# A change to a kernel

A Trainium2 kernel in raw Bass. Each change is traced through the code before it is run; then its result is given, and at the end why.

## The inputs

From the reference program:

~~~python
D_MODEL = 1024
BATCH = 1
SEQ = 256
DEPTH = 2
GRID_W = 64
CTX_LEN = 256
N_MIXERS = 3
CHUNK = 64
EPS = 1e-6
ALPHA = (2 * DEPTH) ** 0.25
BETA = (8 * DEPTH) ** -0.25
M_INNER = 2 * D_MODEL
M_HEADS = 4
M_DV = M_INNER // M_HEADS
M_DQK = M_DV // 2
M_CONV = 3
A_HEADS = 8
A_QLORA = 384
A_KVLORA = 256
A_DNOPE = 128
A_DROPE = 64
A_DV = 128
ROPE_BASE = 10000.0
Q_BLOCK = 128
G_HEADS = 4
G_DK = D_MODEL // (2 * G_HEADS)
G_DV = D_MODEL // G_HEADS
G_RANK = 16
G_TAU = 16.0
FFN_DIM = 2816
FFN_CONV = 3
D_MIX = D_MODEL
N_MIXERS_2 = 4
GROUP_W = D_MIX // N_MIXERS_2
N_PARTS = 10
D_IN = N_PARTS * GROUP_W
CONV_A_K = 31
DIFF_HEADS = 4
DIFF_DQK = GROUP_W // (2 * DIFF_HEADS)
DIFF_DV = 2 * DIFF_DQK
ROPE_HALF = DIFF_DQK // 2
CHUNK_2 = 128
SG_GROUPS = 4
SG_DIM = GROUP_W // SG_GROUPS
CONV_D_K = 3
D_FF = 4 * D_MODEL
_drawn_inputs = setup_inputs
def setup_inputs(seed=0):
    out = dict(first_inputs(seed))
    for name, value in second_inputs(seed + 1).items():
        if name != "x":
            out[name + "_2"] = value
    return out
def setup_inputs(seed=0):
    import zlib
    import numpy as np
    out = dict(_drawn_inputs(seed))
    spreads = {}
    factors = {'ada_b': 3.916,
     'ffn_conv_b': 8.0,
     'm_conv_b': 6.625,
     'm_norm_g': 8.0,
     'a_w_dq': 8.0,
     'a_q_norm': 8.0,
     'a_w_uq': 8.0,
     'a_w_dkv': 4.399,
     'a_kv_norm': 8.0,
     'a_w_ukv': 3.143,
     'a_w_out': 4.073,
     'conv_a_b_2': 8.0,
     'ln_a_g_2': 7.239,
     'ln_a_b_2': 64.0,
     'lam_q1_2': 3.938,
     'lam_k1_2': 5.672,
     'lam_q2_2': 8.0,
     'lam_k2_2': 8.0,
     'subln_g_2': 7.194,
     'sg_ln_g_2': 7.737,
     'sg_ln_b_2': 64.0,
     'sg_b_2': 7.562,
     'norm2_g_2': 3.477}
    for name, (base, spread) in spreads.items():
        noise = np.random.default_rng([zlib.crc32(name.encode()), seed]).standard_normal(out[name].shape)
        drawn = base * np.exp(spread * noise) if base else spread * noise
        out[name] = jnp.asarray(drawn.astype(out[name].dtype))
    for name, factor in factors.items():
        out[name] = (out[name] * factor).astype(out[name].dtype)
    return out
~~~

## The kernel

This version passes the check below. Parts that the changes do not touch are left out, as marked.

~~~python
import math
from contextlib import ExitStack
import numpy as np
import concourse.bass as bass
from concourse import mybir
F32 = mybir.dt.float32
F32R = mybir.dt.float32r
ALU = mybir.AluOpType
ACT = mybir.ActivationFunctionType
AX_X = mybir.AxisListType.X
P = 128
D = 1024
DT = D // P
CTX = 256
T = 512
LAT = slice(CTX, T)
# ... lines 17 to 19 left out
FFN_T = 22
MLA_H = 8
RING = 4
BANKS = 4
UNIT = 1024
# ... lines 25 to 28 left out
ADA_RING = 2
MLA_SCALE = 192 ** -0.5
DIFF_SCALE = 32 ** -0.5
ADA_PACE = {"og": (1, 1), "up": (0, 1), "v": (1, 1), "qk": (1, 1), "mo": (1, 1), "f1": (0, 1), "z0": (0, 1), "z1": (0, 1),
            "g0out0": (1, 1), "f0out0": (1, 1), "dq": (0, 1), "uqn": (0, 1),
            "uqr": (0, 1), "aout": (0, 1), "ukv": (1, 1), "g0out1": (1, 1)}
FRONT = {"f0in0": 2, "dkv": 1, "dkr": 1, "wo0": 2, "wo1": 2}
OUTER = 6
def halves(full):
    return [(slice(0, CTX), 1), (LAT, 0)] if full else [(LAT, 0)]
def rng(full):
    return slice(0, T) if full else LAT
# ... lines 41 to 49 left out
        self.order = order or range(row0, row0 + k_tiles)
        self.chunks = [list(range(k, min(k + self.kc, k_tiles))) for k in range(0, k_tiles, self.kc)]
        self.nch = len(self.chunks)
        self.tpg = 4 if token_major else self.width // P
        self.n_tiles = self.tpg * len(groups)
Z_TILES = ((2, 0), (2, 1), (0, 0), (1, 0), (0, 1), (1, 1), (6, 0), (6, 1), (7, 0), (7, 1), (8, 0), (8, 1), (9, 0), (9, 1),
           (5, 0), (5, 1))
# ... lines 57 to 62 stand in the diff
    return [(h, blocks) for h in range(4) for blocks in ([(0, 1)] if full else []) + [(2,), (3,)]]
def conv_taps():
    first = [(k, 0) for k in range(12)]
    both = [(k, j) for i in range(19) for k, j in ((i, 1), (12 + i, 0))]
    return first + both + [(k, 1) for k in range(19, 31)]
def plan():
    g256 = lambda n, at=0: [span(at + i * 256, width=256) for i in range(n)]
# ... lines 70 to 84 left out
    out += [Linear("dkv", "a_w_dkv", 8, [span(0, width=256)]),
# ... lines 86 to 93 left out
            Linear("aout", "a_w_out", 8, g256(4), full=False, freed_by="dve")]
# ... lines 95 to 166 left out
def two_stacks(nc, A):
    with ExitStack() as ctx:
# ... lines 169 to 171 left out
        def sem(name):
            if name not in sems:
                sems[name] = ctx.enter_context(nc.semaphore(name))
            return sems[name]
# ... lines 176 to 183 left out
        ident = sb("ident", [P, P])
# ... lines 185 to 187 left out
        small = sb("small", [P, 64])
# ... lines 189 to 193 left out
        X = xv[:, 0:8 * T].rearrange("p (t n) -> p t n", n=T)
        TMP = xv[:, 8 * T:16 * T].rearrange("p (t n) -> p t n", n=T)
# ... lines 196 to 235 left out
        with ExitStack() as st:
            vec2 = sb("vec2", [P, NV2], F32, st)
            h_hi = sb("h_hi", [P, 8, T], F32R, st)
            h_lo = sb("h_lo", [P, 8, T], F32R, st)
# ... lines 240 to 242 left out
            with ExitStack() as inner:
                ckv = sb("ckv", [P, 2, T], F32, inner)
# ... lines 245 to 249 left out
                qn = sb("qn", [P, 8, CTX], F32, inner)
                qr = sb("qr", [P, 4, CTX], F32, inner)
                kn = sb("kn", [P, 8, T], F32, inner)
                kr = sb("kr", [P, T], F32, inner)
                vm = sb("vm", [P, 4, D], F32, inner)
# ... lines 255 to 264 left out
                probs = sb("probs", [P, 2, 2, T], F32, inner)
                probs_t = sb("probs_t", [P, 4, T], F32, inner)
                drope = sb("drope", [P, 2, CTX], F32, inner)
                drot = sb("drot", [P, 2, P], F32, inner)
        PS = ctx.enter_context(nc.psum_tensor("PS", [P, 8, T], F32))
        block = ctx.enter_context(nc.Block())
        def w_slot(u):
# ... lines 272 to 279 stand in the diff
                               ("bg", small[0:4, 0:4]), ("lam", small[0:32, 56:64])):
                sp.dma_start(tile, A[name]).then_inc(sem("consts_in"), 16)
            sp.dma_start(cond_row, A["crow"][0:1, :]).then_inc(sem("crow_in0"), 16)
            for i in (4, 0, 5, 1, 6, 2, 7, 3):
                dst = (xv[:] if i < 4 else qk[:].rearrange("p t n -> p (t n)"))[:, (i % 4) * 2 * UNIT:(i % 4 + 1) * 2 * UNIT]
                sp.dma_start(dst, A["ada0"][i]).then_inc(sem(f"ada0_in{i}"), 16)
            ada_out = 0
            for u in range(len(UNITS)):
# ... lines 288 to 294 left out
                while ada_out < len(ADA_MACS) and (ada_out < ADA_RING or ADA_MACS[ada_out - ADA_RING][0] + RING - 1 <= u):
                    if ada_out >= ADA_RING:
                        sp.wait_ge(sem("ada_mac"), ada_steps(ada_out - ADA_RING + 1))
                    slot = ada_out % ADA_RING
                    sp.dma_start(ada_ring[:, slot, :], A["ada"][ada_out]).then_inc(sem(f"ada_in{slot}"), 16)
# ... lines 300 to 302 left out
        def _(pool):
            pool.wait_ge(sem("h_lo"), 8)
# ... lines 305 to 335 left out
            pool.wait_ge(sem("h_lo"), 8 * 3)
            pool.dma_start(X[:, :, 0:CTX], A["ctx2"]).then_inc(sem("ctx2_in"), 16)
            for l in range(2):
                pool.wait_ge(sem("tile_done"), LIN[f"kv{l}"].t0)
                for name, dst, src in (("drope", drope, A["drope"]), ("drot", drot, A["drot"]), ("sgw", sgw, A["sgw"][l])):
                    pool.dma_start(dst[:], src).then_inc(sem("mix_in"), 16)
# ... lines 342 to 345 left out
            pool.dma_start(A["out"], X[:, :, LAT]).then_inc(sem("out_done"), 16)
        @block.tensor
        def _(pe):
# ... lines 349 to 365 left out
            def linear(name, hi, lo, ready=(), each=None, behind=None, between=None):
# ... lines 367 to 370 left out
                for g in range(FRONT.get(name, 0), len(ph.groups)):
                    for c, ks in enumerate(ph.chunks):
# ... lines 373 to 375 left out
                        for m in range(ph.tpg):
# ... lines 377 to 380 left out
                            for kk, k in enumerate(ks):
                                if each and g == 0 and m == 0:
                                    pe.wait_ge(sem(each[0]), each[1] + k + 1)
# ... lines 384 to 404 left out
            def front(names, hi, lo, each):
# ... lines 406 to 423 left out
                for k in range(OUTER):
                    pe.wait_ge(sem(each[0]), each[1] + k + 1)
                    for ph, g, m in parts:
                        products(ph, g, m, k)
                for ph, g, m in parts:
                    for k in range(OUTER, 8):
                        if (ph, g, m) == parts[0]:
                            pe.wait_ge(sem(each[0]), each[1] + k + 1)
# ... lines 432 to 445 left out
            def residual_product(name, hi, lo, full, mean, **more):
                r = rng(full)
                if mean:
                    n, width = nln[0], T if full else CTX
                    def first_sum(g):
                        if g == 1:
                            pe.wait_ge(sem("tiles_added"), nacc[0] + 1)
                            pe.matmul(PS[:, 4, r], ones[:], MEAN[:, r], start=True, stop=True).then_inc(sem("shift_sum"), 1)
                    linear(name, hi, lo, behind=first_sum, **more)
                    nln[0] += 1
                    nacc[0] += 7
                    nsq[0] += 8
                    pe.wait_ge(sem("tiles_added"), nacc[0])
                    pe.matmul(PS[:, 4, r], ones[:], MEAN[:, r], start=True, stop=False)
                    pe.wait_ge(sem("var"), ncall[0])
                    ncall[0] += 1
                    pe.wait_ge(sem("sq_used"), nsq[0] - 1)
                    pe.matmul(PS[:, 5, r], ones[:], RSTD[:, r], start=True, stop=False)
                    pe.wait_ge(sem("free_dve"), LIN[name].free0 + 8)
                    pe.matmul(PS[:, 4, r], ones[:], X[:, 7, r], start=False, stop=True).then_inc(sem("xsum"), 1)
                    pe.wait_ge(sem("sq_made"), nsq[0])
                    pe.matmul(PS[:, 5, r], ones[:], SQ(nsq[0] - 1)[:, 0:width], start=False, stop=True).then_inc(sem("sq_used"), 1)
                else:
                    linear(name, hi, lo, **more)
                    pe.wait_ge(sem("var"), ncall[0])
                    ncall[0] += 1
                    nsq[0] += 8
                    pe.wait_ge(sem("sq_used"), nsq[0])
                    pe.matmul(PS[:, 5, r], ones[:], RSTD[:, r], start=True, stop=True).then_inc(sem("xsum"), 1)
                if name != "g1out1":
                    keep_busy(({True: 14, False: 8} if mean else {True: 14, False: 7})[full])
# ... lines 477 to 534 left out
            def head_scores(h):
# ... lines 536 to 538 left out
                for b in range(4):
                    if h:
                        pe.wait_ge(sem("pv_used"), 4 * h - 4 + (1, 1, 2, 3)[b])
                    bank, cols = score_span(b)
# ... lines 543 to 546 left out
            def turn_weights(h):
                for b in range(4):
# ... lines 549 to 553 left out
                    for s in range(2 if b < 2 else 4):
                        bank, at = ((4, 5, 3, 3)[s], b * P if s < 2 else (s - 2) * CTX + (b - 2) * P)
# ... lines 556 to 566 left out
            def turn_heads(h, banks):
# ... lines 568 to 570 left out
                for e in range(4):
                    if e == 3 and h < NH - 1:
                        pe.wait_ge(sem("wraw"), 8 * (h + 2))
                    for b in range(4):
                        mm = pe.transpose(PS[:, banks[e], b * P:(b + 1) * P], gated(h, b)[:, e * P:(e + 1) * P], ident[:])
# ... lines 576 to 592 left out
            residual_product("mout", *heads, True, True, ready=[("pv_used", 14)], each=("hs_lo", 0), between=behind_mout)
            def feed_forward(tag, full, n_h):
                mean, n = tag[0] == "f", 11 if tag[0] == "f" else 16
                if f"{tag}in0" in FRONT:
                    front((f"{tag}in0",), *hx(full), ("h_lo", 8 * n_h))
                    linear(f"{tag}in0", *hx(full))
                else:
                    linear(f"{tag}in0", *hx(full), each=("h_lo", 8 * n_h))
                linear(f"{tag}out0", *hid(full), each=("hid_lo", hid0[tag]))
                linear(f"{tag}in1", *hx(full))
                residual_product(f"{tag}out1", *hid(full), full, mean, each=("hid_lo", hid0[tag] + n))
            feed_forward("f0", True, 1)
            hl = (lambda k: h_hi[:, k, LAT], lambda k: h_lo[:, k, LAT])
            front(("dkv", "dkr"), *hx(True), ("h_lo", 16))
            sum_squares(2, 5, slice(0, T), ones[:], T)
            linear("dq", *hl)
            ckv_x = (lambda k: ckv_hi[:, k, :], lambda k: ckv_lo[:, k, :])
            sum_squares(3, 5, slice(0, CTX), ones[:], CTX)
            linear("ukn", *ckv_x, ready=[("c_lo", 2)])
            linear("ukv", *ckv_x)
            linear("uqn", lambda k: cq_hi[:, k, :], lambda k: cq_lo[:, k, :], ready=[("c_lo", 5)])
            linear("uqr", lambda k: cq_hi[:, k, :], lambda k: cq_lo[:, k, :])
            pe.wait_ge(sem("free_act"), LIN["uqr"].free0 + LIN["uqr"].n_tiles)
            pe.wait_ge(sem("arope_in"), 32)
            for i in range(5):
                src = kr[:, LAT] if i == 4 else qr[:, i, :]
                pe.matmul(PS[:, 4 + i // 2, (i % 2) * CTX:(i % 2 + 1) * CTX], arot[:], src, start=True, stop=True)\
                    .then_inc(sem("rot"), 1)
# ... lines 621 to 631 stand in the diff
                if h > 1:
# ... lines 633 to 655 stand in the diff
                full = l == 0
                if l == 0:
                    pe.wait_ge(sem("var"), ncall[0])
                    pe.matmul(PS[:, 5, 0:CTX], ones[:], RSTD[:, 0:CTX], start=True, stop=True)
                    sum_squares(8, 5, LAT, ones[:], CTX)
                    keep_busy(12)
                linear(f"kv{l}", *hx(True), each=("h_lo", 8 * (4 + 2 * l)))
# ... lines 663 to 688 left out
                def rotation_product(bank, part, i):
                    pe.matmul(PS[:, bank, part * CTX:(part + 1) * CTX], drot[:, 0, :], z[:, i, LAT], start=True, stop=True)\
                        .then_inc(sem("rot"), 1)
                def keys_and_values():
                    pe.wait_ge(sem("free_act"), zp.free0)
                    pe.wait_ge(sem("lam_prod"), l + 1)
                    pe.matmul(PS[:, 6, 0:2], ones[0:32, :], small[0:32, 48:50], start=True, stop=True).then_inc(sem("lam_mm"), 1)
# ... lines 696 to 698 left out
                    for t in range(4):
                        for j in range(2):
                            at = (t % 2) * CTX + j * P
                            mm = pe.transpose(PS[:, 4 + t // 2, at:at + P], z[:, 8 + j, t * P:(t + 1) * P], ident[:])
# ... lines 703 to 722 left out
                def scores(i):
# ... lines 724 to 728 left out
                    pe.wait_ge(sem("att_e"), base + i)
# ... lines 730 to 735 left out
                    mm.then_inc(sem("att_s"), 1)
# ... lines 737 to 747 left out
                def values(h):
# ... lines 749 to 755 left out
                    mm.then_inc(sem("att_o"), 1)
# ... lines 757 to 830 left out
        def _(act):
            nsplit, nsq, nsd, chain = [0], [0], [0], [0]
            def split_to(n):
                while nsplit[0] < min(n, len(UNITS)):
# ... lines 835 to 839 left out
                    act.activation(w_hi[:, s, 0:w], raw[:, s, 0:w], ACT.Copy).then_inc(sem("w_hi"), 1)
# ... lines 841 to 849 left out
            def square(ap, width, bias=0.0):
                if nsq[0] >= 2:
                    act.wait_ge(sem("sq_used"), nsq[0] - 1)
                act.activation(SQ(nsq[0])[:, 0:width], ap, ACT.Square, bias=bias).then_inc(sem("sq_made"), 1)
                nsq[0] += 1
            def root(ap, bank, cols, count, xsum=None):
# ... lines 856 to 860 left out
                act.activation(ap, PS[:, bank, cols], ACT.Ln, scale=1.0 / count, bias=eps[:]).then_inc(sem("var"), 1)
                act.wait_ge(sem("var"), nsd[0])
                act.activation(ap, ap, ACT.Exp, scale=-0.5).then_inc(sem("rstd"), 1)
# ... lines 864 to 871 left out
            for half in range(2):
                act.wait_ge(sem("shift_mm"), half + 1)
                act.activation(shift_row[:, half * T:(half + 1) * T], PS[0:2, 4 + half, :], ACT.Copy).then_inc(sem("shift_row"), 1)
# ... lines 875 to 877 left out
                act.activation(h0_hi[:, t, :], MT[:, t, :], ACT.Copy).then_inc(sem("h_hi"), 1)
# ... lines 879 to 889 left out
            def up(i, t):
                act.wait_ge(sem("tile_done"), t + 1)
                act.activation(m_hi[:, i, :], PS[:, t % BANKS, :], ACT.Copy).then_inc(sem("up_hi"), 1)
# ... lines 893 to 897 left out
            def values(i, t):
# ... lines 899 to 902 left out
                act.activation(V[:, s, g * T:(g + 1) * T], PS[:, t % BANKS, :], ACT.Copy).then_inc(sem("free_act"), 1)
            phase("v", values)
            act.wait_ge(sem("gate_w_in"), 16)
            act.activation(gate_hi[:], gate_w[:], ACT.Copy).then_inc(sem("gate_whi"), 1)
            ph = LIN["qk"]
            for i in range(16):
                act.activation(m_hi[:, i, :], qk[:, i, :], ACT.Copy).then_inc(sem("xc_hi"), 1)
                if i % 4 == 3:
                    split_to(ph.u0 + LEAD + i // 4 + 1)
            def q_or_k(i, t):
# ... lines 913 to 917 left out
                if i == 5:
                    act.wait_ge(sem("gate_neg"), 1)
                    act.activation(gates[:, 4:6, :], gates[:, 4:6, :], ACT.Exp).then_inc(sem("gate_exp"), 1)
                    act.wait_ge(sem("gate_exp"), 1)
                    act.activation(gates[:, 4:6, :], gates[:, 4:6, :], ACT.Ln, bias=1.0).then_inc(sem("gate_ln"), 1)
                if i == 11:
                    act.wait_ge(sem("gate_g"), 1)
                    for d in range(2):
                        act.activation(rows[32 * d:32 * d + 4, :], gates[:, d, :], ACT.Copy).then_inc(sem("rows"), 1)
                if i == 13:
                    act.wait_ge(sem("gcol_t"), 1)
                    act.activation(wgt[:, 3872:3904], PS[:, 4, 32:64], ACT.Exp, scale=-1.0).then_inc(sem("floor"), 1)
# ... lines 930 to 950 left out
            def head_squares(h):
                for b in range(4):
# ... lines 953 to 955 left out
                    act.activation(WD[:, 0, (b % 3) * T:(b % 3 + 1) * T], gated(h, b), ACT.Square, accum_out=hsq[:, b:b + 1]).then_inc(sem("hsq"), 1)
                act.wait_ge(sem("hvar"), h + 1)
                act.activation(hrs, hrs, ACT.Sqrt).then_inc(sem("hsd"), 1)
            def head_norm(h):
                act.wait_ge(sem("hrs"), h + 1)
                for b in range(4):
                    act.activation(gated(h, b), gated(h, b), ACT.Identity, scale=hrs[:, b:b + 1]).then_inc(sem("hs_norm"), 1)
            def head_hi(h, banks):
                for e in range(4):
# ... lines 965 to 967 left out
                    act.activation(hs_hi(i), PS[:, banks[e], :], ACT.Identity, scale=vec1[:, g:g + 1]).then_inc(sem("hs_hi"), 1)
            og = LIN["og"]
            for h in range(NH):
# ... lines 971 to 978 left out
                for b in range(4):
                    lo, hi = w_span(b)
                    act.activation(WD[:, 0, lo:hi], WD[:, 0, lo:hi], ACT.Identity, scale=inv[:, 0, b:b + 1]).then_inc(sem("wscale"), 1)
# ... lines 982 to 985 left out
                for s in range(3):
                    act.activation(WD[:, 1, s * T:(s + 1) * T], PS[:, (4, 5, 3)[s], :], ACT.Copy).then_inc(sem("wt"), 1)
# ... lines 988 to 995 left out
            def centred(name, full, n, following=None):
# ... lines 997 to 1008 left out
                act.activation(TMP[:, 1, r], PS[:, 4, r], ACT.Square, scale=1.0 / D).then_inc(sem("d2"), 1)
# ... lines 1010 to 1013 left out
                act.activation(RSTD[:, r], RSTD[:, r], ACT.Ln, bias=eps[:]).then_inc(sem("var"), 1)
                act.wait_ge(sem("var"), nsd[0])
                act.activation(RSTD[:, r], RSTD[:, r], ACT.Exp, scale=-0.5).then_inc(sem("rstd"), 1)
            def h_tiles(n_h, full, chunk, par, following=None):
                for t in range(8):
# ... lines 1019 to 1021 left out
                    for i, (c, v) in enumerate(halves(full)):
                        ins = act.activation(h_hi[:, t, c], TMP[:, t % 4, c], ACT.Identity,
                                             bias=mod[:, par, 8 * chunk + t, v:v + 1])
                    ins.then_inc(sem("h_hi"), 1)
# ... lines 1026 to 1030 left out
            def residual_bias(n, t, cols, bias):
                act.wait_ge(sem("xn"), 8 * n + t + 1)
                act.activation(X[:, t, cols], X[:, t, cols], ACT.Identity, bias=bias).then_inc(sem("xb"), 1)
            def conv_ffn(tag, full, n):
                r = rng(full)
                for half in range(2):
                    ph = LIN[f"{tag}in{half}"]
                    split_to(ph.u0 + ph.nch + LEAD)
                    for f in range(11):
                        act.wait_ge(sem("free_dve"), ph.free0 + 2 * f + 1)
                        act.activation(TMP[:, 2 + f % 2, r], TMP[:, f % 2, r], ACT.Silu).then_inc(sem("sg"), 1)
                        split_to(ph.u0 + (f + 2) * ph.nch + LEAD)
                        act.wait_ge(sem("free_dve"), ph.free0 + 2 * f + 2)
                        act.activation(hid_hi[:, f, r], TMP[:, 4 + f % 2, r], ACT.Copy).then_inc(sem("hid_hi"), 1)
# ... lines 1045 to 1050 left out
            def mlp(tag, full):
                r = rng(full)
                for half in range(2):
                    ph = LIN[f"{tag}in{half}"]
                    base = hid0[tag] + 16 * half
                    def hi(i):
                        act.wait_ge(sem("prod"), base - 44 + i + 1)
                        act.activation(hid_hi[:, i, r], TMP[:, 4 + i % 2, r], ACT.Copy).then_inc(sem("hid_hi"), 1)
                    def relu(i, t):
# ... lines 1060 to 1062 left out
                        act.activation(TMP[:, i % 2, r], PS[:, t % BANKS, r], ACT.Relu).then_inc(sem("free_act"), 1)
# ... lines 1064 to 1074 left out
            for t in range(8):
                residual_bias(1, t, LAT, small[:, 32 + t:33 + t])
            def copy_to(aps, full=True):
                def evacuate(i, t):
                    act.wait_ge(sem("tile_done"), t + 1)
                    act.activation(aps(i), PS[:, t % BANKS, rng(full)], ACT.Copy).then_inc(sem("free_act"), 1)
                return evacuate
            phase("dkv", copy_to(lambda i: ckv[:, i, :]))
            for t in range(2):
                act.wait_ge(sem("free_act"), LIN["dkv"].free0 + t + 1)
                square(ckv[:, t, :], T)
            def c_hi(i):
                act.wait_ge(sem("c_made"), i + 1)
                dst, src = (ckv_hi[:, i, :], ckv[:, i, :]) if i < 2 else (cq_hi[:, i - 2, :], cq[:, i - 2, :])
                act.activation(dst, src, ACT.Copy).then_inc(sem("c_hi"), 1)
            phase("dkr", copy_to(lambda i: kr[:, :]))
# ... lines 1091 to 1096 left out
                square(cq[:, t, :], CTX)
            phase("ukn", copy_to(lambda i: kn[:, i, :]))
            root(MEAN[:, 0:CTX], 5, slice(0, CTX), 3 * P)
            for i in (2, 3, 4):
                c_hi(i)
            phase("ukv", copy_to(lambda i: vm[:, i % 4, (i // 4) * T:(i // 4 + 1) * T]))
            phase("uqn", copy_to(lambda i: qn[:, i, :], False))
# ... lines 1104 to 1112 stand in the diff
                act.wait_ge(sem("att_o"), h + 1)
                act.activation(h_hi[:, h, LAT], PS[:, 2 + h % 2, 0:CTX], ACT.Copy).then_inc(sem("o_hi"), 1)
# ... lines 1115 to 1132 stand in the diff
            centred("f1out1", False, 3)
            for t in range(8):
                act.wait_ge(sem("xn"), 24 + t + 1)
                square(X[:, t, LAT], CTX, vec1[:, V1["ln_b"] + 24 + t:V1["ln_b"] + 25 + t])
            def squares_behind(name, full):
                ph, r = LIN[name], rng(full)
                for g in range(5):
# ... lines 1140 to 1148 left out
            for l in range(2):
# ... lines 1150 to 1157 left out
                def probs_copy(i):
                    h, blocks = slots[i]
                    act.wait_ge(sem("att_t"), base + i + 1)
                    if h:
                        act.wait_ge(sem("att_o"), att0 + h)
                    nb = len(blocks)
                    act.activation(probs_t[:, 0:4 // nb, blocks[0] * P:(blocks[0] + nb) * P],
                                   PS[:, 7, :].rearrange("p (s q) -> p s q", q=nb * P), ACT.Copy).then_inc(sem("att_pt"), 1)
                def exponentials(i):
                    h, blocks = slots[i]
                    c = 8 + 16 * (i % 2)
                    act.wait_ge(sem("att_nb"), base + i + 1)
                    for x in range(len(blocks)):
                        for j in range(2):
                            e, cols = len(blocks) * j + x, slice(x * CTX, x * CTX + T // len(blocks))
                            ins = act.activation(probs[:, i % 2, j, cols], PS[:, 2 + j, cols], ACT.Exp, bias=small[:, c + 4 + e:c + 5 + e], scale=DIFF_SCALE,
                                                 accum_out=small[:, c + 8 + e:c + 9 + e])
                    ins.then_inc(sem("att_e"), 1)
# ... lines 1176 to 1183 left out
                def root_ln(ap, bank, count):
                    act.wait_ge(sem("sq_used"), nsq_after[nsd[0]])
                    nsd[0] += 1
                    act.activation(ap, PS[:, bank, r], ACT.Ln, scale=1.0 / count, bias=eps[:]).then_inc(sem("var"), 1)
                def root_exp(ap, k):
                    act.wait_ge(sem("var"), k)
                    act.activation(ap, ap, ACT.Exp, scale=-0.5).then_inc(sem("rstd"), 1)
                def y_hi(p):
# ... lines 1192 to 1195 left out
                    act.activation(h_hi[:, Y_ORDER[p], r], TMP[:, p % 4, r], ACT.Copy).then_inc(sem("y_hi"), 1)
                for i in range(16):
# ... lines 1198 to 1200 left out
                    act.activation(z[:, 2 * part + j, r], PS[:, i % 2, r], ACT.Copy).then_inc(sem("free_act"), 1)
# ... lines 1202 to 1208 left out
                    if i == 0:
# ... lines 1210 to 1214 left out
                        act.activation(small[:, 50:52], PS[:, 6, 0:2], ACT.Exp).then_inc(sem("lam_exp"), 1)
# ... lines 1216 to 1270 left out
                for j in range(2):
# ... lines 1272 to 1274 left out
                    act.activation(TMP[:, (5 + j) % 4, r], conv[:, j, r], ACT.Silu, bias=vec2[:, b:b + 1],
                                   scale=vec2[:, g:g + 1]).then_inc(sem("conv_y"), 1)
# ... lines 1277 to 1285 left out
        def _(dve):
# ... lines 1287 to 1312 left out
            def chained():
                chain[0] += 1
                return chain[0]
# ... lines 1316 to 1327 left out
            def mean(count, cols):
                nmean[0] += 1
                dve.wait_ge(sem("xsum"), nmean[0])
                dve.tensor_scalar(MEAN[:, cols], PS[:, 4, cols], 1.0 / count, None, ALU.mult).then_inc(sem("dve_chain"), 1)
                dve.wait_ge(sem("dve_chain"), chained())
            def modulation(layer, lo, hi, nv=2, gains=()):
# ... lines 1334 to 1343 left out
                bias = vec[:, at + lo:at + hi].rearrange("p (m v) -> p m v", v=1).broadcast_to([P, hi - lo, nv])
                dve.tensor_tensor(mod[:, par, lo:hi, 0:nv], sums, bias, ALU.add).then_inc(sem("mod_read"), 1)
                nmod[0] += 1
                dve.wait_ge(sem("mod_read"), nmod[0])
                for chunk in (1, 4):
                    if lo <= 8 * chunk < hi:
                        scale = mod[:, par, 8 * chunk:8 * chunk + 8, 0:nv]
                        dve.tensor_scalar(scale, scale, 1.0, None, ALU.add).then_inc(sem("dve_chain"), 1)
                        dve.wait_ge(sem("dve_chain"), chained())
# ... lines 1353 to 1355 left out
                            dve.tensor_tensor(scale, scale, gain, ALU.mult).then_inc(sem("dve_chain"), 1)
                            dve.wait_ge(sem("dve_chain"), chained())
            def affine(par, chunk, col, nv):
                scale, shift = (mod[:, par, 8 * c:8 * c + 8, 0:nv] for c in (chunk + 1, chunk))
                gain, bias = (vec1[:, V1[name] + col:V1[name] + col + 8] for name in ("ln_g", "ln_b"))
# ... lines 1361 to 1364 left out
                    dve.tensor_tensor(out, a, b, op).then_inc(sem("dve_chain"), 1)
                    dve.wait_ge(sem("dve_chain"), chained())
                for at, v in ((24, gain), (32, bias)):
                    dve.tensor_scalar(small[:, at:at + 8], v, ALPHA, None, ALU.mult).then_inc(sem("dve_chain"), 1)
                    dve.wait_ge(sem("dve_chain"), chained())
# ... lines 1370 to 1384 left out
                dve.wait_ge(sem("h_hi"), t + 1)
                dve.tensor_tensor(h0_lo[:, t, :], MT[:, t, :], h0_hi[:, t, :].bitcast(F32), ALU.subtract)\
                    .then_inc(sem("h_lo"), 1)
# ... lines 1388 to 1407 left out
                    dve.tensor_scalar(dst, src, taps[1], bias, ALU.mult, ALU.add).then_inc(sem("dve_chain"), 1)
                    dve.wait_ge(sem("dve_chain"), chained())
                else:
                    dve.tensor_scalar(dst, src, taps[1], None, ALU.mult).then_inc(sem("dve_chain"), 1)
                    dve.wait_ge(sem("dve_chain"), chained())
                dve.scalar_tensor_tensor(out=d[:, :, 1:], in0=s[:, :, 0:CTX - 1], scalar=taps[0], in1=d[:, :, 1:],
                                         op0=ALU.mult, op1=ALU.add).then_inc(sem("dve_chain"), 1)
                dve.wait_ge(sem("dve_chain"), chained())
# ... lines 1416 to 1420 left out
                    ins.then_inc(sem("dve_chain"), 1)
                    dve.wait_ge(sem("dve_chain"), chained())
# ... lines 1423 to 1430 left out
                    dve.wait_ge(sem("h_lo"), 8)
# ... lines 1432 to 1455 left out
                dve.tensor_scalar(gates[:, 4:6, :], gates[:, 2:4, :], -1.0, None, ALU.mult).then_inc(sem("dve_chain"), 1)
                dve.wait_ge(sem("dve_chain"), chained())
# ... lines 1458 to 1460 left out
                dve.tensor_scalar(gates[:, 2:4, :], gates[:, 2:4, :], 0.0, None, ALU.min).then_inc(sem("dve_chain"), 1)
                dve.wait_ge(sem("dve_chain"), chained())
                dve.tensor_tensor(gates[:, 2:4, :], gates[:, 2:4, :], gates[:, 4:6, :], ALU.subtract)\
                    .then_inc(sem("dve_chain"), 1)
                dve.wait_ge(sem("dve_chain"), chained())
# ... lines 1466 to 1468 left out
                        dve.tensor_tensor_scan(d, s, s, 0.0, op, ALU.bypass).then_inc(sem("dve_chain"), 1)
                        dve.wait_ge(sem("dve_chain"), chained())
                        return
                    dve.tensor_tensor_scan(d[:, 0:CTX][:, ::-1], s[:, 0:CTX][:, ::-1], s[:, 0:CTX][:, ::-1], 0.0, op, ALU.bypass)\
                        .then_inc(sem("dve_chain"), 1)
                    dve.wait_ge(sem("dve_chain"), chained())
                    dve.tensor_tensor_scan(d[:, LAT][:, ::-1], s[:, LAT][:, ::-1], s[:, LAT][:, ::-1], d[:, 0:1], op, ALU.bypass)\
                        .then_inc(sem("dve_chain"), 1)
                    dve.wait_ge(sem("dve_chain"), chained())
# ... lines 1478 to 1502 left out
            def head_weights(h):
                for i in range(8):
# ... lines 1505 to 1507 left out
                    bank, cols = score_span(b)
                    dve.wait_ge(sem("wsel"), 8 * h + i + 1)
                    dve.wait_ge(sem("scores"), 4 * h + max(b + 1, 2))
                    dve.scalar_tensor_tensor(out=WD[:, d, lo + first:hi], in0=WD[:, d, lo + first:hi], scalar=1.0,
                                             in1=PS[:, bank, cols][:, first:], op0=ALU.min, op1=ALU.mult,
                                             accum_out=den[:, d, b:b + 1]).then_inc(sem("wraw"), 1)
# ... lines 1514 to 1516 left out
                    .then_inc(sem("dve_chain"), 1)
                dve.wait_ge(sem("dve_chain"), chained())
                dve.tensor_tensor(den, den, floor[:, :, :, h], ALU.max).then_inc(sem("dve_chain"), 1)
                dve.wait_ge(sem("dve_chain"), chained())
                dve.reciprocal(inv, den).then_inc(sem("inv"), 1)
# ... lines 1522 to 1528 left out
            def head_gated(h):
# ... lines 1530 to 1536 left out
                dve.reciprocal(hrs, hrs).then_inc(sem("hrs"), 1)
# ... lines 1538 to 1549 left out
            dve.tensor_scalar(X[:, :, :], X[:, :, :], ALPHA, None, ALU.mult).then_inc(sem("dve_chain"), 1)
            dve.wait_ge(sem("dve_chain"), chained())
            nacc, nln = [0], [0]
            def residual(name, full, par, chunk, adds=None):
# ... lines 1554 to 1560 left out
                def shifted():
                    dve.wait_ge(sem("shift_sum"), n_ln + 1)
                    dve.tensor_scalar(TMP[:, 0, r], PS[:, 4, r], 1.0 / (2 * P), None, ALU.mult).then_inc(sem("dve_chain"), 1)
                    dve.wait_ge(sem("dve_chain"), chained())
                    for j in range(4, 8):
                        dve.tensor_tensor(X[:, j, r], X[:, j, r], TMP[:, 0, r], ALU.subtract).then_inc(sem("presub"), 1)
                    dve.wait_ge(sem("free_dve"), done + 4)
                    for j in range(4):
                        dve.tensor_tensor(X[:, j, r], X[:, j, r], TMP[:, 0, r], ALU.subtract).then_inc(sem("xp"), 1)
# ... lines 1570 to 1608 left out
            def h_tiles(n_h, full, par, chunk, n_ln=None, following=None):
                def lo(t):
                    dve.wait_ge(sem("h_hi"), 8 * n_h + t + 1)
# ... lines 1612 to 1614 left out
                    ins.then_inc(sem("h_lo"), 1)
                for t in range(8):
                    if t >= 4:
                        dve.wait_ge(sem("h_lo"), 8 * n_h + t - 3)
# ... lines 1619 to 1631 left out
            def less_mean(t, r):
                dve.tensor_tensor(X[:, t, r], X[:, t, r], MEAN[:, r], ALU.subtract).then_inc(sem("xd"), 1)
            def centred(full, n_ln):
# ... lines 1635 to 1637 left out
                dve.scalar_tensor_tensor(out=RSTD[:, r], in0=PS[:, 5, r], scalar=1.0 / D, in1=TMP[:, 1, r],
                                         op0=ALU.mult, op1=ALU.subtract).then_inc(sem("lvar"), 1)
# ... lines 1640 to 1646 left out
            def conv_ffn(tag, layer, full):
                r = rng(full)
                for half in range(2):
# ... lines 1650 to 1656 left out
                    for f in range(11):
# ... lines 1658 to 1660 left out
                        bias = col(vec1, V1["ffn_conv_b"] + layer * FFN_T + tile)
# ... lines 1662 to 1690 left out
            for t in range(8):
                residual_scale(t, LAT, small[:, 24 + t:25 + t])
# ... lines 1693 to 1695 left out
            def c_lo(i):
                dve.wait_ge(sem("c_hi"), i + 1)
                dst, src, hi = (ckv_lo, ckv, ckv_hi) if i < 2 else (cq_lo, cq, cq_hi)
                j = i if i < 2 else i - 2
                dve.tensor_tensor(dst[:, j, :], src[:, j, :], hi[:, j, :].bitcast(F32), ALU.subtract).then_inc(sem("c_lo"), 1)
            for t in range(2):
                dve.scalar_tensor_tensor(out=ckv[:, t, :], in0=ckv[:, t, :], scalar=col(vec1, V1["a_kv_norm"] + t),
# ... lines 1703 to 1715 left out
            def rotate(i, n, n0, ap, table, bank):
                dve.wait_ge(sem("rot"), n0 + min(i // 2 * 2 + 2, n))
                tmp = TMP[:, i, 0:CTX]
                dve.tensor_tensor(tmp, PS[:, bank + i // 2, (i % 2) * CTX:(i % 2 + 1) * CTX], table[:, 1, :], ALU.mult)
                dve.tensor_tensor(ap, ap, table[:, 0, :], ALU.mult).then_inc(sem("dve_chain"), 1)
                dve.wait_ge(sem("dve_chain"), chained())
                dve.tensor_tensor(ap, ap, tmp, ALU.add).then_inc(sem("roped"), 1)
            for i in range(5):
                rotate(i, 5, 0, kr[:, LAT] if i == 4 else qr[:, i, :], arope, 4)
            dve.wait_ge(sem("roped"), 5)
            def context_square(t):
                sq0 = nsq_after[3]
                dve.wait_ge(sem("sq_made"), sq0 + t + 1)
                if t > 1:
                    dve.wait_ge(sem("sq_used"), sq0 + t)
                first = SQ(sq0)[:, 0:CTX] if t == 1 else RSTD[:, 0:CTX]
# ... lines 1732 to 1758 stand in the diff
            affine(1, 3, 16, 1)
            centred(False, 2)
            h_tiles(3, False, 1, 3, 2)
            conv_ffn("f1", 1, False)
            dve.wait_ge(sem("vec2_in"), 16)
            modulation(2, 0, 48, gains=(V2["norm1_g_2"], V2["norm2_g_2"]))
            centred(False, 3)
            for t in range(2, 8):
                less_mean(t, LAT)
            for t in range(8):
                dve.wait_ge(sem("xd"), 24 + t + 1)
                residual_scale(t, LAT, col(vec1, V1["ln_g"] + 24 + t))
            for t in range(8):
                dve.wait_ge(sem("sq_made"), nsq_after[nvar[0]] - 8 + t + 1)
                dve.tensor_scalar(X[:, t, LAT], X[:, t, LAT], col(vec1, V1["ln_b"] + 24 + t), None, ALU.add)\
# ... lines 1774 to 1779 left out
            def mlp(tag, full, par):
                r = rng(full)
                for half in range(2):
                    name = f"{tag}in{half}"
                    base = hid0[tag] + 16 * half
                    def lo(i):
                        dve.wait_ge(sem("hid_hi"), base + i + 1)
                        dve.tensor_tensor(hid_lo[:, i, r], TMP[:, 4 + i % 2, r], hid_hi[:, i, r].bitcast(F32), ALU.subtract)\
                            .then_inc(sem("hid_lo"), 1)
                    def square_relu(i, t):
                        dve.wait_ge(sem("free_act"), LIN[name].free0 + i + 1)
                        dve.wait_ge(sem("hid_lo"), base + i - 1)
                        dve.tensor_tensor(TMP[:, 4 + i % 2, r], TMP[:, i % 2, r], TMP[:, i % 2, r], ALU.mult)\
# ... lines 1793 to 1799 left out
            for l in range(2):
# ... lines 1801 to 1815 left out
                def gated_linear_unit(j):
                    dve.wait_ge(sem("sig"), 2 * l + j + 1)
                    dve.tensor_tensor(glu[:, j, seqs, 15:15 + CTX], segments(z[:, j, r]), segments(z[:, 2 + j, r]), ALU.mult)\
                        .then_inc(sem("dve_chain"), 1)
                    dve.wait_ge(sem("dve_chain"), chained())
                def convolve(count):
                    for _ in range(min(count, len(taps))):
                        k, j = taps.pop(0)
                        dst, src = segments(conv[:, j, r]), glu[:, j, seqs, k:k + CTX]
# ... lines 1825 to 1833 left out
                def turned(i, bank, part, n_rot):
# ... lines 1835 to 1837 left out
                    dve.tensor_tensor(ap, ap, drope[:, 0, :], ALU.mult).then_inc(sem("dve_chain"), 1)
                    dve.wait_ge(sem("dve_chain"), chained())
                    dve.tensor_tensor(ap, ap, tmp, ALU.add).then_inc(sem("roped"), 1)
                def lambdas():
                    dve.wait_ge(sem("lam_exp"), l + 1)
                    dve.tensor_tensor(small[:, 52:53], small[:, 51:52], small[:, 50:51], ALU.subtract).then_inc(sem("dve_chain"), 1)
                    dve.wait_ge(sem("dve_chain"), chained())
                    dve.tensor_scalar(small[:, 53:54], small[:, 52:53], -lam_init, None, ALU.add).then_inc(sem("lam"), 1)
                    dve.tensor_scalar(small[:, 54:55], col(vec2, V2["subln_g_2"] + l), 1.0 - lam_init, None, ALU.mult)\
                        .then_inc(sem("dve_chain"), 1)
                    dve.wait_ge(sem("dve_chain"), chained())
                    dve.wait_ge(sem("lam"), l + 1)
                def maxima(i):
                    c, nb = 8 + 16 * (i % 2), len(slots[i][1])
                    dve.wait_ge(sem("att_s"), base + i + 1)
                    dve.tensor_reduce(small[:, c:c + 2 * nb], PS[:, 2:4, :].rearrange("p a (b k) -> p (a b) k", b=nb), AX_X, ALU.max)\
                        .then_inc(sem("dve_chain"), 1)
                    dve.wait_ge(sem("dve_chain"), chained())
                    dve.tensor_scalar(small[:, c + 4:c + 4 + 2 * nb], small[:, c:c + 2 * nb], -DIFF_SCALE, None, ALU.mult)\
                        .then_inc(sem("att_nb"), 1)
                def factors(i):
                    c, nb = 8 + 16 * (i % 2), len(slots[i][1])
                    dve.wait_ge(sem("att_e"), base + i + 1)
                    dve.reciprocal(small[:, c + 12:c + 12 + 2 * nb], small[:, c + 8:c + 8 + 2 * nb]).then_inc(sem("dve_chain"), 1)
                    dve.wait_ge(sem("dve_chain"), chained())
                    second = small[:, c + 12 + nb:c + 12 + 2 * nb]
                    dve.tensor_scalar(second, second, small[:, 53:54], None, ALU.mult).then_inc(sem("att_r"), 1)
# ... lines 1865 to 1873 left out
                def out_tile(j):
                    dve.wait_ge(sem("att_o"), att0 + 2 * j + 2)
# ... lines 1876 to 1888 left out
                def short_conv(j):
                    out = y_slot(1 + j)
                    dve.tensor_tensor(z[:, 16 + j, r], z[:, 16 + j, r], z[:, 18 + j, r], ALU.mult).then_inc(sem("dve_chain"), 1)
                    dve.wait_ge(sem("dve_chain"), chained())
# ... lines 1893 to 1899 left out
                dve.memset(glu[:].rearrange("p j s n -> p (j s n)"), 0.0).then_inc(sem("dve_chain"), 1)
                dve.wait_ge(sem("dve_chain"), chained())
                for i in range(16):
# ... lines 1903 to 1927 left out
                    if i == 8:
                        mean(CTX, r)
                        for j in range(2):
                            dve.tensor_tensor(z[:, 12 + j, r], z[:, 12 + j, r], MEAN[:, r], ALU.subtract).then_inc(sem("n2_xc"), 1)
                    if i == 10:
                        out_tile(0)
                    if i == 13:
                        rstd()
                        y_diff(0)
                        for j in range(2):
                            dve.wait_ge(sem("sg_mm"), 2 * l + j + 1)
                            bias = sgb[:, j, :].rearrange("p (c q) -> p c q", c=1).broadcast_to([P, n // P, P])
# ... lines 1940 to 1944 left out
                    if i == 14:
                        mean(CTX, r)
                        for j in range(2):
                            dve.tensor_tensor(conv[:, j, r], conv[:, j, r], MEAN[:, r], ALU.subtract).then_inc(sem("n2_xc"), 1)
# ... lines 1949 to 1999 left out
def kernel(**inputs):
# ... lines 2001 to 2013 left out
    shift, scale = a["ada_w"][0][:, :D], a["ada_w"][0][:, D:2 * D]
# ... lines 2015 to 2057 left out
~~~

## The check

Each version is built for the chip and then run in the instruction-level simulator with its race detector on. The run must end, and the outputs must be finite and agree with the reference within bounds. A version can fail by a data race, a semaphore race, a deadlock, NaN or inf, wrong values, a read of memory that it has not written, or a refusal by the build. The simulator fills memory that was never written with NaN and refuses most reads of bytes that still belong to an earlier tile.

## Change 1, to the kernel above

~~~diff
--- before.py
+++ after.py
@@ -57,6 +57,7 @@
 Y_ORDER = (2, 6, 7, 4, 5, 0, 1, 3)
 TURN_AT = ((3, 4, 5, 6, 7, 8, 9, 10, 11, 12, 13, 14), (4, 6, 7, 9, 10, 12, 13, 14))
 SCORE_AT = tuple((2,) + at[:-1] for at in TURN_AT)
+ATT_BANK, ATT_TMP, ATT_COL = (0, 1, 6), (0, 1, 6), (8, 16, 0)
 GROUP_SUM_AT = (11, 12)
 LN_EXP = "natural_log_exp_and_others"
 def att_slots(full):
@@ -272,8 +273,8 @@
             return u % RING
         def SQ(n):
             return TMP[:, 4 + n % 2]
-        def scale_of(i, j):
-            return TMP[:, 4 + i % 2, j * P:(j + 1) * P]
+        def turned_probs(h):
+            return ckv if h % 2 else TMP[:, 2:4, :]
         @block.sync
         def _(sp):
             for name, tile in (("cond", cond[:]), ("ones", ones[:]), ("ident", ident[:]), ("vec1", vec1[:]),
@@ -621,11 +622,12 @@
             pe.wait_ge(sem("roped"), 5)
             def mla_scores(i):
                 h, tt = divmod(i, 2)
-                if i - 1 > 0:
-                    pe.wait_ge(sem("att_e"), i - 1)
+                bank = ATT_BANK[i % 3]
+                if i > 2:
+                    pe.wait_ge(sem("att_e"), i - 2)
                 b = 64 * (h % 2)
-                pe.matmul(PS[:, i % 2, :], qn[:, h, tt * P:(tt + 1) * P], kn[:, h, :], start=True, stop=False)
-                pe.matmul(PS[:, i % 2, :], qr[b:b + 64, h // 2, tt * P:(tt + 1) * P], kr[b:b + 64, :],
+                pe.matmul(PS[:, bank, :], qn[:, h, tt * P:(tt + 1) * P], kn[:, h, :], start=True, stop=False)
+                pe.matmul(PS[:, bank, :], qr[b:b + 64, h // 2, tt * P:(tt + 1) * P], kr[b:b + 64, :],
                           start=False, stop=True).then_inc(sem("att_s"), 1)
             def mla_values(h):
                 pe.wait_ge(sem("att_pt"), 2 * h + 2)
@@ -633,23 +635,24 @@
                     pe.wait_ge(sem("o_lo"), h - 1)
                 for s in range(4):
                     mm = pe.matmul(PS[:, 2 + h % 2, 0:CTX], vm[:, s, h * P:(h + 1) * P],
-                                   TMP[:, 2 + s // 2, (s % 2) * CTX:(s % 2 + 1) * CTX], start=(s == 0), stop=(s == 3))
+                                   turned_probs(h)[:, s // 2, (s % 2) * CTX:(s % 2 + 1) * CTX], start=(s == 0), stop=(s == 3))
                 mm.then_inc(sem("att_o"), 1)
             mla_scores(0)
+            mla_scores(1)
             for i in range(16):
-                if i < 15:
-                    mla_scores(i + 1)
+                if i < 14:
+                    mla_scores(i + 2)
                 pe.wait_ge(sem("att_p"), i + 1)
                 if i - 1 > 0:
                     pe.wait_ge(sem("att_pt"), i - 1)
                 for s in range(4):
-                    mm = pe.transpose(PS[:, 4 + i % 2, s * P:(s + 1) * P], TMP[:, i % 2, s * P:(s + 1) * P], ident[:])
+                    mm = pe.transpose(PS[:, 4 + i % 2, s * P:(s + 1) * P], TMP[:, ATT_TMP[i % 3], s * P:(s + 1) * P], ident[:])
                 mm.then_inc(sem("att_t"), 1)
-                if i and i % 2 == 0:
-                    mla_values(i // 2 - 1)
+                if i > 2 and i % 2:
+                    mla_values((i - 3) // 2)
             mla_values(7)
             nsq[0] += 8
-            residual_product("aout", *hl, False, True, ready=[("o_lo", 8)])
+            residual_product("aout", *hl, False, True, ready=[("att_e", 16)], each=("o_lo", 0))
             feed_forward("f1", False, 3)
             item = [16]
             for l in range(2):
@@ -1104,9 +1107,9 @@
             phase("uqr", copy_to(lambda i: qr[:, i, :], False))
             def att_copy(i):
                 act.wait_ge(sem("att_t"), i + 1)
-                if i // 2 > 0:
-                    act.wait_ge(sem("att_o"), i // 2)
-                dst = TMP[:, 2:4, :].rearrange("p a (b q) -> p (a b) q", q=CTX)[:, :, (i % 2) * P:(i % 2 + 1) * P]
+                if i // 2 > 1:
+                    act.wait_ge(sem("att_o"), i // 2 - 1)
+                dst = turned_probs(i // 2).rearrange("p a (b q) -> p (a b) q", q=CTX)[:, :, (i % 2) * P:(i % 2 + 1) * P]
                 act.activation(dst, PS[:, 4 + i % 2, :].rearrange("p (s q) -> p s q", s=4), ACT.Copy)\
                     .then_inc(sem("att_pt"), 1)
             def o_hi(h):
@@ -1115,18 +1118,20 @@
             only_split("uqr")
             for i in range(16):
                 act.wait_ge(sem("att_nb"), i + 1)
-                c = 8 * (i % 2)
-                act.activation(TMP[:, i % 2, :], PS[:, i % 2, :], ACT.Exp, bias=small[:, 8 + c:9 + c], scale=MLA_SCALE,
-                               accum_out=small[:, 9 + c:10 + c]).then_inc(sem("att_e"), 1)
-                if i:
-                    att_copy(i - 1)
-                if i >= 3 and i % 2:
-                    o_hi((i - 3) // 2)
+                c = ATT_COL[i % 3]
+                act.activation(TMP[:, ATT_TMP[i % 3], :], PS[:, ATT_BANK[i % 3], :], ACT.Exp, bias=small[:, c:c + 1], scale=MLA_SCALE,
+                               accum_out=small[:, c + 1:c + 2]).then_inc(sem("att_e"), 1)
+                if i > 1:
+                    att_copy(i - 2)
+                if i >= 5 and i % 2:
+                    o_hi((i - 5) // 2)
                 if i == 1:
                     act.wait_ge(sem("ctx2_in"), 16)
                 if i % 2:
                     square(X[:, i // 2, 0:CTX], CTX)
+            att_copy(14)
             att_copy(15)
+            o_hi(6)
             o_hi(7)
             layer_norm("aout", 2, False, 3, 3, 1)
             conv_ffn("f1", False, 2)
@@ -1732,27 +1737,31 @@
                 dve.tensor_tensor(RSTD[:, 0:CTX], first, SQ(sq0 + t)[:, 0:CTX], ALU.add)\
                     .then_inc(sem("sq_used"), 2 if t == 1 else 1)
             def mla_probs(i):
-                c = 8 * (i % 2)
+                c, slot = ATT_COL[i % 3], ATT_TMP[i % 3]
                 dve.wait_ge(sem("att_e"), i + 1)
-                dve.reciprocal(small[:, 11 + c:12 + c], small[:, 9 + c:10 + c]).then_inc(sem("dve_chain"), 1)
+                dve.reciprocal(small[:, c + 3:c + 4], small[:, c + 1:c + 2]).then_inc(sem("dve_chain"), 1)
                 dve.wait_ge(sem("dve_chain"), chained())
-                dve.tensor_scalar(TMP[:, i % 2, :], TMP[:, i % 2, :], small[:, 11 + c:12 + c], None, ALU.mult)\
+                dve.tensor_scalar(TMP[:, slot, :], TMP[:, slot, :], small[:, c + 3:c + 4], None, ALU.mult)\
                     .then_inc(sem("att_p"), 1)
             def o_lo(h):
                 dve.wait_ge(sem("o_hi"), h + 1)
                 dve.tensor_tensor(h_lo[:, h, LAT], PS[:, 2 + h % 2, 0:CTX], h_hi[:, h, LAT].bitcast(F32), ALU.subtract)\
                     .then_inc(sem("o_lo"), 1)
-            for i in range(16):
-                c = 8 * (i % 2)
-                dve.wait_ge(sem("att_s"), i + 1)
-                dve.tensor_reduce(small[:, 10 + c:11 + c], PS[:, i % 2, :], AX_X, ALU.max).then_inc(sem("dve_chain"), 1)
-                dve.wait_ge(sem("dve_chain"), chained())
-                dve.tensor_scalar(small[:, 8 + c:9 + c], small[:, 10 + c:11 + c], -MLA_SCALE, None, ALU.mult)\
-                    .then_inc(sem("att_nb"), 1)
-                mla_probs(i)
+            for i in range(17):
+                if i < 16:
+                    c = ATT_COL[i % 3]
+                    dve.wait_ge(sem("att_s"), i + 1)
+                    dve.tensor_reduce(small[:, c + 2:c + 3], PS[:, ATT_BANK[i % 3], :], AX_X, ALU.max).then_inc(sem("dve_chain"), 1)
+                    dve.wait_ge(sem("dve_chain"), chained())
+                    dve.tensor_scalar(small[:, c:c + 1], small[:, c + 2:c + 3], -MLA_SCALE, None, ALU.mult)\
+                        .then_inc(sem("att_nb"), 1)
+                if i:
+                    mla_probs(i - 1)
+                if i >= 5 and i % 2:
+                    o_lo((i - 5) // 2)
                 if i >= 3 and i % 2:
-                    o_lo((i - 3) // 2)
                     context_square(i // 2)
+            o_lo(6)
             o_lo(7)
             dve.wait_ge(sem("xb"), 16)
             residual("aout", False, 1, 2, "tiles")
~~~

### Trace

1. Hunks in order.
 - Constants: score banks (0,1,6), TMP slots (0,1,6) and `small` column bases (8,16,0), all picked by i%3.
 - `scale_of` goes; `turned_probs(h)` gives `ckv` for odd h and TMP[2:4] for even h.
 - `mla_scores`: bank by i%3, wait `att_e` >= i-2.
 - `mla_values`: moving operand from `turned_probs`.
 - PE loop: scores run two ahead, transposes read TMP slot 0/1/6, values move to odd i.
 - `aout`: `ready` changes from `("o_lo", 8)` to `("att_e", 16)`, plus `each=("o_lo", 0)`.
 - ACT: `att_copy` waits one head less and lags two; `o_hi` lags to (i-5)//2; a tail of copies 14, 15 and o_hi 6, 7.
 - DVE: 17 trips, `mla_probs(i-1)`, `o_lo((i-5)//2)`, tail o_lo 6, 7.

2. Score banks. Does scores(3) overwrite bank 0 early? It waits `att_e` >= 1, so exp(0) is done, and exp(0) waited `att_nb` 1, behind the reduce. Scores(15) in bank 0 waits 13, so exp(12) is done. Scores(2) in bank 6 has no wait of its own. That bank held the fifth rotation product (4 + 4//2), whose reader precedes the `roped` count of 5 that PE awaits. Banks 0 and 1 last held `uqr` tiles, covered by the wait for `free0 + n_tiles`. Closed.

3. TMP slots. Exp(i) overwrites the slot read by transposes(i-3). At trip i-1 ACT ran `att_copy(i-3)`, which waits `att_t` >= i-2, exactly those transposes. For i=3 that is att_copy(0) at trip 2. Slot 6 clashes neither with the squares (slots 4, 5) nor with rotation (0 to 4). Every printed use of slot 6 under the name `TMP` is new here; the definition lines of other views are left out.

4. Turned probabilities. Head 2's copies (i=4,5) overwrite TMP[2:4] and wait `att_o` >= 1, which is values(0). Head 3 overwrites `ckv` and waits 2. In general head h waits h-1, covering values(h-2). The first write into `ckv` is copy 2. Its last earlier readers are the hi copies on ACT and the c_lo subtractions; PE awaited `c_lo` before `ukn`, and ACT reaches copy 2 through `att_t` 3 from PE. `ckv` is F32 [P,2,T], so both the rearranged copy and the [P,256] slices fit. Closed.

5. `small` columns. Base 0 reuses columns 0 to 3, where `bg` lay on partitions 0 to 3; its printed load is for the gates, long past. Affine uses 24 to 39 and lam 48 to 63. Bias column at i: the previous reader was exp(i-3), awaited by mla_probs(i-3) at DVE trip i-2. The factor column is reread only after `att_e` i+1, behind `att_t` i-2 and so `att_p` i-2. No overlap follows.

6. Deadlock, middle trip i=7. DVE needs scores(7), issued at PE trip 5 after `att_e` 5. It then needs exp(6), then o_lo(1), which needs o_hi(1) at ACT trip 7. ACT there first runs exp(7), given by this DVE trip's `att_nb`, then copy 5, needing transposes(5) and `att_p` 6 from DVE trip 6. o_hi(1) needs values(1) at PE trip 5, which needs `att_pt` 4 from ACT trip 5. The chain goes backwards only. Square 3 waits for context_square(2) at DVE trip 5. First trip: scores 0, 1, 2 are issued before PE waits `att_p` 1, which DVE posts at trip 1 using scores(1). Last: DVE trip 16 gives mla_probs(15), PE trip 15 transposes, ACT's tail copies 14 and 15. No cycle.

7. Values banks inside the loop. Values(h) in bank 2+h%2 waits `o_lo` >= h-1, so o_lo(h-2) has read it. Values(7) waits 6, meaning o_lo(5). Thus when values(7) starts, bank 2 still holds head 6 for o_hi(6) and o_lo(6), and bank 3 takes head 7. Correct so far, but two unread banks remain after the loop.

8. `aout` start. Which PSUM bank does its first tile use? Evacuation uses `PS[:, t % BANKS, ...]` with the running tile number t, since `tile_done` is awaited at t+1. Counts mod 4 before it: `up`, `v`, `qk` and `og` are 16 tiles each, `mout` 8; the `f0` in halves are 22 each (`free0 + 2 * f + 2`, eleven f), the outs 8 each: all together 0 mod 4. Then `dkv` 2 tiles, `dkr` 1 (`kr[:, :]`), `dq` 3 (384 columns, c_hi 2,3,4), `ukn` 8, `ukv` 8, `uqn` 8, `uqr` 4: 34, which is 2 mod 4. So `aout`, with `g256(4)` and two tiles per group, places group 0 in banks 2 and 3. Some plan lines are left out; these counts come from the consumers.

9. What orders that write? The old `("o_lo", 8)` held PE until both banks were read. Now `("att_e", 16)` adds nothing: values(7) already awaited `att_pt` 16, behind exp(15). The `each` wait for k=0 is `o_lo` >= 1, satisfied since DVE trip 5. The first product of tile m=0 therefore writes bank 2 right after values(7) is issued. ACT's o_hi(6) comes after `att_copy(15)`, and DVE's o_lo(6) after that; neither is awaited by PE before k=6. A bank-free wait on the previous tile of the linear (`uqr`) would already be met. Tile m=1 then writes bank 3 before o_lo(7), if a chunk holds fewer than all eight k.

10. Could the count be off so that group 0 sits in banks 0 and 1? Then exp 16 would cover them, and group 1 in banks 2 and 3 would come after the k=7 wait for `o_lo` 8. The three odd-sized phases sum to 6, and nothing printed offsets that. PE writing a bank that ACT or DVE reads in the same quadrants is, in the Trainium skill's PSUM page, a collision the hardware does not arbitrate.

11. Other checks: `context_square` keeps its counts, t=1..7 at odd trips, and the k waits in g=0, m=0 do protect the operands h_hi and h_lo. The loop itself holds. The forecast is an unordered access to bank 2 (then 3) between `aout`'s first products and o_hi/o_lo of heads 6 and 7; wrong values would be only its consequence. The remaining doubt is the tile count, inferred through unseen plan lines.

Verdict before the run: it fails with a data race (chance of passing: 21 in 100).

### Result

The version failed with a data race.

~~~text
PsumBankConflict: PSUM bank conflict (core 0): Activation READ(PS) and the earlier PE WRITE(PS) both use PSUM bank 2, partitions 0-31, and nothing orders them: the earlier instruction is PE instruction #5121 and engine Activation is only synchronized with PE instructions through #5106.
Prior Instruction I-7219 :  PE Matmult out=[dt.float32@PS_set+1280:[[4096, 128], [1, 256]]] in=[dt.float32r@h_lo_set+1792:[[4096, 128], [1, 256]], dt.float32r@w_hi_set+768:[[4096, 128], [1, 128]]] start_tensor_calc=False stop_tensor_calc=False tile_size=(128, 128) tile_position=(0, 0) 
Current Instruction I-16005 : ACT Activation wait:S[att_o]>=7 out=[dt.float32r@h_hi_set+3328:[[4096, 128], [1, 256]]] in=[dt.float32@PS_set+1024:[[4096, 128], [1, 256]], 0, 1, 0] func=ActivationFunctionType.Copy  update:S[o_hi]++1
~~~

## Trying a fix

Step 9 of the trace found this. The PE write at `PS_set+1280` is `aout`'s k=3, m=0 product in bank 2; the Activation read at 1024, waiting `att_o` >= 7, is `o_hi(6)`. `ready` must again supply `("o_lo", 8)`, covering both readers of banks 2 and 3.

~~~diff
--- before.py
+++ after.py
@@ -653,5 +653,5 @@
             mla_values(7)
             nsq[0] += 8
-            residual_product("aout", *hl, False, True, ready=[("att_e", 16)], each=("o_lo", 0))
+            residual_product("aout", *hl, False, True, ready=[("o_lo", 8)])
             feed_forward("f1", False, 3)
             item = [16]
~~~

At `o_lo` 8 every `o_hi` and `o_lo` has read banks 2 and 3, and `h_hi` and `h_lo` are whole, so `each` is not needed. The tail on ACT and DVE waits for nothing in `aout`, so no cycle arises. The three-deep loop, `turned_probs` and the lagged copies stay. A hidden clash over `ckv`, TMP slot 6 or the `small` columns remains possible, but the run had reached head 6's last copy without reporting one. Chance of passing: 89 in 100.

The patched version passed the check.

The pass bears out the order at bank 2; the bank 3 hazard was never reported alone, and the patched version was not run on a chip. That `linear` waits on `ready` before its first product rests on left-out lines, and the pass agrees with it. The patch cures the fault but gives up the change's early start of `aout`. "must again supply" is too strong: `o_lo` 7 frees bank 2, and head 7's output could move to another bank in `mla_values`, `o_hi` and `o_lo`.

## Why change 1 failed

The old wait ordered two things: the operands, and both output banks. `each` orders only the operands, and `("att_e", 16)` adds nothing behind `mla_values(7)`.

The Trainium skill's PSUM page says a TensorE write against a ScalarE read in one bank and quadrant raises `PSUM_COLLISION`, disjoint columns included, with mostly wrong read data. A chip is harmed if they overlap in time (not run).

The trace in hindsight. Steps 8 and 9 decided it, and the message confirms the bank.

Step 6 is false in "Square 3 waits for context_square(2) at DVE trip 5". `square` waits `nsq[0] - 1`, base+2 for square 3, and `context_square(1)` supplies that with its increment of 2 at DVE trip 3. The no-deadlock conclusion is unchanged.

The result settles step 8's count modulo 4, inferred through left-out plan lines, and step 10's doubt. Step 9's bank 3 write before `o_lo(7)` depended on the unseen chunk size; no run shows it. The patched version awaits `o_lo` 8 before the first product, so that hazard is gone whatever the chunk size.

To carry over. When a whole-phase wait is relaxed to per-operand waits, list what else it protected: here it also freed the PSUM banks that the next product's rotating tile number selects, and accesses by two engines to one bank and quadrant that nothing orders conflict even at disjoint columns.
